# A change to a kernel

A Trainium2 kernel in raw Bass. Each change is traced through the code before it is run; then its result is given, and at the end why.

## The inputs

From the reference program:

~~~python
D_MODEL = 1024
BATCH = 1
SEQ = 1024
DEPTH = 1
BRANCH_WIDTH = D_MODEL // 2
HEAD_DIM = 64
N_BRANCH = 4
CONV_WIDTH_A = BRANCH_WIDTH
CONV_K = 3
NSA_HEADS = BRANCH_WIDTH // HEAD_DIM
NSA_KV_GROUPS = 2
NSA_REP = NSA_HEADS // NSA_KV_GROUPS
NSA_WIDTH = NSA_HEADS * HEAD_DIM
KV_WIDTH = NSA_KV_GROUPS * HEAD_DIM
CMP_BLOCK = 32
CMP_STRIDE = 16
SLC_BLOCK = 64
SLC_TOPN = 16
WIN = 512
Q_BLOCK = 128
NEG = -1e30
FORCE = 1e6
POOL_WINDOWS = (2, 4, 8, 16)
POOL_GROUPS = len(POOL_WINDOWS)
POOL_GROUP_DIM = BRANCH_WIDTH // POOL_GROUPS
POOL_WIDTH = BRANCH_WIDTH
SGU_CHUNK = 128
SGU_GROUPS = 4
SGU_WIDTH = BRANCH_WIDTH
SGU_GROUP_DIM = SGU_WIDTH // SGU_GROUPS
D_FF = 2816
FF_CONV_K = 3
RMS_EPS = 1e-6
IN_SPLITS = (CONV_WIDTH_A, CONV_WIDTH_A, CONV_WIDTH_A, NSA_WIDTH, 6 * KV_WIDTH, 3 * NSA_HEADS,
             POOL_WIDTH, 2 * SGU_WIDTH, N_BRANCH * D_MODEL)
N_IN = sum(IN_SPLITS)
kernel_name = 'hybrid_gated_parallel_mixer'
_drawn_inputs = setup_inputs
def setup_inputs(seed: int = 0) -> dict:
    key = jax.random.key(seed)
    k = jax.random.split(key, 20)
    f32 = jnp.float32
    nrm = lambda kk, shape: jax.random.normal(kk, shape, f32)
    L = DEPTH
    return {
        'x': nrm(k[0], (BATCH, SEQ, D_MODEL)),
        'norm1_g': 1.0 + 0.1 * nrm(k[1], (L, D_MODEL)),
        'w_in': nrm(k[2], (L, D_MODEL, N_IN)) * D_MODEL ** -0.5,
        'conv_a_w': nrm(k[3], (L, CONV_K, CONV_WIDTH_A)) * CONV_K ** -0.5,
        'qk_norm_g': 1.0 + 0.1 * nrm(k[4], (L, 4, HEAD_DIM)),
        'cmp_pe': 0.5 * nrm(k[5], (L, 2, CMP_BLOCK, HEAD_DIM)),
        'cmp_w1': nrm(k[6], (L, 2, CMP_BLOCK * HEAD_DIM, HEAD_DIM)) * (CMP_BLOCK * HEAD_DIM) ** -0.5,
        'cmp_w2': nrm(k[7], (L, 2, HEAD_DIM, HEAD_DIM)) * HEAD_DIM ** -0.5,
        'pool_w': nrm(k[8], (L, POOL_GROUPS, POOL_GROUP_DIM, POOL_GROUP_DIM)) * POOL_GROUP_DIM ** -0.5,
        'pool_scale': 1.0 + 0.1 * nrm(k[9], (L, POOL_WIDTH)),
        'sgu_norm_g': 1.0 + 0.1 * nrm(k[10], (L, SGU_WIDTH)),
        'sgu_w': nrm(k[11], (L, SGU_GROUPS, SGU_CHUNK, SGU_CHUNK)) * SGU_CHUNK ** -0.5,
        'sgu_b': 1.0 + 0.1 * nrm(k[12], (L, SGU_GROUPS, SGU_CHUNK)),
        'w_branch': nrm(k[13], (L, N_BRANCH, BRANCH_WIDTH, D_MODEL)) * BRANCH_WIDTH ** -0.5,
        'w_o': nrm(k[14], (L, D_MODEL, D_MODEL)) * D_MODEL ** -0.5,
        'norm2_g': 1.0 + 0.1 * nrm(k[15], (L, D_MODEL)),
        'w_up': nrm(k[16], (L, D_MODEL, 2 * D_FF)) * D_MODEL ** -0.5,
        'conv_ff_w': nrm(k[17], (L, FF_CONV_K, D_FF)) * FF_CONV_K ** -0.5,
        'w_down': nrm(k[18], (L, D_FF, D_MODEL)) * D_FF ** -0.5,
    }
def setup_inputs(seed=0):
    import zlib
    import numpy as np
    out = dict(_drawn_inputs(seed))
    spreads = {}
    factors = {'qk_norm_g': 8.0, 'sgu_norm_g': 2.76}
    for name, (base, spread) in spreads.items():
        noise = np.random.default_rng([zlib.crc32(name.encode()), seed]).standard_normal(out[name].shape)
        drawn = base * np.exp(spread * noise) if base else spread * noise
        out[name] = __import__('jax').numpy.asarray(drawn.astype(out[name].dtype))
    for name, factor in factors.items():
        out[name] = (out[name] * factor).astype(out[name].dtype)
    return out
~~~

## The kernel

This version passes the check below. Parts that the changes do not touch are left out, as marked.

~~~python
from contextlib import ExitStack
import numpy as np
import concourse.bass as bass
from concourse import mybir
ALU = mybir.AluOpType
ACT = mybir.ActivationFunctionType
F32 = mybir.dt.float32
F32R = mybir.dt.float32r
BF16 = mybir.dt.bfloat16
AX = mybir.AxisListType.X
P = 128
S = 1024
DM = 1024
BW = 512
HD = 64
GROUPS = 2
REP = 4
# ... lines 18 to 22 left out
EPS = 1e-6
NEG = -1e30
POOL_WINDOWS = (2, 4, 8, 16)
TT = S // P
KT = DM // P
BK = BW // P
# ... lines 29 to 37 left out
COL_GATE = COL_KV + 6 * KV
COL_POOL = COL_GATE + 3 * GROUPS * REP
COL_SGU = COL_POOL + BW
# ... lines 41 to 55 left out
class Chain:
    def __init__(self, eng, sem):
        self.eng, self.sem, self.n, self.base, self.at = eng, sem, 0, 0, 0
# ... lines 59 to 64 left out
        ins.then_inc(self.sem, 1)
        self.n += 1
    def wait(self):
        self.eng.wait_ge(self.sem, self.base + self.n)
# ... lines 69 to 75 stand in the diff
def after(eng, semaphore, base, n):
    if n > 0:
        eng.wait_ge(semaphore, base + n)
# ... lines 79 to 117 left out
        for n, last in enumerate(last_unit):
# ... lines 119 to 129 left out
def build(nc, x, norm1_g, w_in, conv_a_w, qk_norm_g, cmp_pe, cmp_w1, cmp_w2, pool_w, pool_scale,
# ... lines 131 to 141 left out
    with ExitStack() as ctx:
        def place(name, at_kb, shape, dt):
            return nc.alloc_sbuf_tensor_at(name, shape, dt, offset=SBUF_BASE + int(at_kb * KB))
        def sem(name):
            return ctx.enter_context(nc.semaphore(name))
        actT_h = place("actT_h", 0, [P, KT, S], F32R)
        actT_l = place("actT_l", 32, [P, KT, S], F32R)
        outb_h = place("outb_h", 64, [P, BK, S], F32R)
        outb_l = place("outb_l", 80, [P, BK, S], F32R)
        x_in = place("x_in", 64, [P, TT, DM], F32)
        w1 = place("w1", 72, [P, 2, L16, HD], F32)
        kcT = place("kcT", 88, [P, 2, S], F32)
        raw = place("raw", 96, [P, 2, 1024], F32)
# ... lines 155 to 163 left out
        qT = place("qT", 146, [P, REP, S], F32R)
        kAB = place("kAB", 162, [P, 4, S], F32R)
# ... lines 166 to 169 left out
        junk = place("junk", 162, [P, DM], F32)
# ... lines 171 to 176 left out
        ck2 = place("ck2", 187.25, [CW, HD], F32)
        ckd = place("ckd", 187.5, [CW, 2, 2, HD], F32)
        ring_h = place("ring_h", 104, [P, 2, 1024], F32R)
# ... lines 180 to 199 stand in the diff
        sgu_sq = place("sgu_sq", 200, [P, BW], F32)
        sgu_g = place("sgu_g", 160, [P, BW], F32)
        sgu_bias = place("sgu_bias", 162, [P, BK, P], F32)
# ... lines 203 to 205 left out
        sgu_u = place("sgu_u", 168, [P, BK, S], F32)
        sgu_vh = place("sgu_vh", 152, [P, 2, BW], F32R)
        sgu_vl = place("sgu_vl", 156, [P, 2, BW], F32R)
# ... lines 209 to 218 left out
        ffc = place("ffc", 88, [P, 2, S], F32)
# ... lines 220 to 239 left out
        ssq = small("ssq", [P, TT])
# ... lines 241 to 251 left out
        va = place("va", 202.25, [P, 4, TT], F32)
# ... lines 253 to 258 left out
        bank = ctx.enter_context(nc.psum_tensor("bank", [P, 8, HALF], F32))
        flat = bank[:, :, :].rearrange("p b n -> p (b n)")
        x_loaded = [sem(f"x_loaded{t}") for t in range(TT)]
# ... lines 262 to 267 left out
        sq_done = sem("sq_done")
# ... lines 269 to 317 left out
        mm_done = sem("mm_done")
        freed = sem("freed")
        sig_done = sem("sig_done")
        acc_done = sem("acc_done")
        convc_done = sem("convc_done")
        obh_done = sem("obh_done")
        obl_done = sem("obl_done")
        poolw_loaded = sem("poolw_loaded")
# ... lines 326 to 328 left out
        poolp_done = sem("poolp_done")
# ... lines 330 to 333 left out
        v_mm = sem("v_mm")
        gelu_done = sem("gelu_done")
        sguc_loaded = sem("sguc_loaded")
        sguw_masked = sem("sguw_masked")
        va_done = sem("va_done")
        vr_done = sem("vr_done")
# ... lines 340 to 344 left out
        vsl_done = sem("vsl_done")
        mix_mm = sem("mix_mm")
        mix_done = sem("mix_done")
# ... lines 348 to 354 stand in the diff
        ffc_done = sem("ffc_done")
        silu_done = sem("silu_done")
        ffh_done = sem("ffh_done")
# ... lines 358 to 366 left out
        w_in_k = w_in[0].rearrange("(k p) n -> p k n", p=P)
# ... lines 368 to 384 left out
        def _(sp):
            sp.dma_start(x_in[:, 0, :], x[0, 0:P, :]).then_inc(x_loaded[0], 16)
            sp.dma_start(norm1_b[:, :], norm1_g[0].partition_broadcast(P)).then_inc(norm_loaded, 16)
            for at, src, n in ((C_CA, conv_a_w[0].rearrange("j c -> (j c)"), 3 * BK),
                               (C_CF, conv_ff_w[0].rearrange("j c -> (j c)"), 3 * FT), (C_PS, pool_scale[0], BK)):
                sp.dma_start(chan_rows[at:at + n, :], src.rearrange("(k p) -> k p", p=P)).then_inc(const_loaded, 16)
# ... lines 391 to 393 left out
            for t in range(1, TT):
                sp.dma_start(x_in[:, t, :], x[0, t * P:(t + 1) * P, :]).then_inc(x_loaded[t], 16)
            sp.dma_start(gains[:, :, :].rearrange("p a d -> p (a d)"),
                         qk_norm_g[0].rearrange("a d -> (a d)").partition_broadcast(P)).then_inc(const2_loaded, 16)
            sp.dma_start(w2[:, :, :], cmp_w2[0].rearrange("j d e -> d j e")).then_inc(const2_loaded, 16)
            for g in range(GROUPS):
                if g:
                    sp.wait_ge(wpl_done, g * (SPLITS - len(POOL_SPLITS)))
                    sp.wait_ge(wpl_pool, g * len(POOL_SPLITS))
                for c in SPLIT_ORDER:
                    if c < 2:
                        sp.dma_start(raw_piece(c), w_in_k[:, 4 * c:4 * c + 4, COL_Q + g * QW:COL_Q + (g + 1) * QW]).then_inc(wp_loaded[c], 16)
                    elif c < 6:
                        if g and c == 2:
                            sp.wait_ge(qkT_done, g * TT)
# ... lines 409 to 413 left out
                    else:
                        sp.dma_start(graw[:, :, :], w_in_k[:, :, COL_GATE + g * GW:COL_GATE + (g + 1) * GW]).then_inc(wp_loaded[c], 16)
                if g == 0:
                    sp.wait_ge(xn_done, 4)
# ... lines 418 to 422 left out
            sp.wait_ge(wpl_done, GROUPS * (SPLITS - len(POOL_SPLITS)))
            def load(m, slot, dst, src):
                sp.wait_ge(pl_done, m + 1)
                sp.sem_inc(passed, 1)
                sp.dma_start(dst, src).then_inc(piece_loaded[slot], 16)
            def ring_piece(slot, k=KT):
                return raw[:, slot, 0:k * P].rearrange("p (k n) -> p k n", k=k)
            def load_merge(b, turn, m0):
# ... lines 431 to 433 left out
                for a in range(2):
                    load(turn * 4 + (m0 + 2 * a), 0, ring_piece(0), w_in_k[:, :, bass.ds(g0[a], P)])
                    load(turn * 4 + (m0 + 2 * a + 1), 1, ring_piece(1, BK), wb[:, :, bass.ds(y0[a], P)])
            def sp_value(v):
                return v if isinstance(v, int) else sp.snap(v)
            with sp.Fori(0, KT // 2) as t:
                load_merge(1, t, PIECE["merge1"])
            for c in range(3 * BK):
                col = (BW, 2 * BW, 0)[c % 3] + (c // 3) * P
# ... lines 443 to 454 stand in the diff
                load(PIECE["u"] + c, c % 2, ring_piece(c % 2), w_in_k[:, :, COL_SGU + c * P:COL_SGU + (c + 1) * P])
            with sp.Fori(0, KT // 2) as t:
                load_merge(3, t, PIECE["merge3"])
            for c in range(KT):
                load(PIECE["wo"] + c, c % 2, raw[:, c % 2, :], w_o[0, c * P:(c + 1) * P, :])
            sp.wait_ge(mgl_done, 1)
# ... lines 461 to 468 stand in the diff
                for c in range(4):
                    load(t * 4 + (PIECE["ff"] + c), c % 2, ring_piece(c % 2),
                         w_up[0].rearrange("(k p) n -> p k n", p=P)[:, :, bass.ds(cols[c], P)])
                for a in range(2):
                    sp.wait_ge(wdl_done, t * 2 + (a + 1))
                    sp.dma_start(wd_raw[:, a, :], w_down[0].rearrange("r n -> (r n)")[bass.ds(rows[a], P * DM)].rearrange("(p n) -> p n", p=P)).then_inc(wd_loaded[a], 16)
            for t in range(TT):
                sp.wait_ge(d_done, 2 + (FT // 2 - 1) * TT + t + 1)
                sp.dma_start(out[0, t * P:(t + 1) * P, :], x2[:, t, :]).then_inc(out_done, 16)
            sp.wait_ge(out_done, 16 * TT)
        @block.gpsimd
        def _(pool):
# ... lines 481 to 500 left out
            with pool.Fori(0, GROUPS) as g:
                for m, c in enumerate(POOL_SPLITS):
                    pool.wait_ge(wp_loaded[c], g * (16 * SPLIT_DMAS[c]) + 16 * SPLIT_DMAS[c])
                    pool.sem_inc(passed, 1)
# ... lines 505 to 509 left out
                for slot in slots:
# ... lines 511 to 520 left out
                    if slot["sum"] is not None:
                        i = slot["sum"]
                        pool.wait_ge(gated, g * NT + 3 * i + 3)
                        o = [o_gated[:, (3 * i + b) % 4, :] for b in range(3)]
                        nc.gpsimd.tensor_tensor(o[0], o[0], o[1], ALU.add).then_inc(pool_chain, 1)
# ... lines 526 to 535 stand in the diff
            pool.dma_start(sgu_w32[:, :, :], sgu_w[0].rearrange("g t s -> t g s")).then_inc(sguc_loaded, 16)
            pool.wait_ge(sguc_loaded, 48)
            nc.gpsimd.affine_select(out=sgu_w32[:, :, :], in_=sgu_w32[:, :, :], compare_op=ALU.is_ge, fill=0.0,
# ... lines 539 to 549 stand in the diff
                    act.wait_ge(xT_done, t)
                    nc.scalar.activation(actT_h[:, :, (t - 1) * P:t * P], turned_tile(0, t - 1), ACT.Copy).then_inc(xh_done, 1)
            with act.Fori(0, GROUPS) as g:
                for c in SPLIT_ORDER:
# ... lines 554 to 565 left out
                for t in range(TT + 1):
# ... lines 567 to 574 left out
                    if t < TT:
                        act.wait_ge(qa_done, g * TT + t + 1)
                        nc.scalar.activation(qr[:, :], qa[:, :], ACT.Sqrt).then_inc(qr_done, 1)
# ... lines 578 to 629 left out
            def high(m, slot, dst, src):
                act.wait_ge(piece_loaded[slot], (m // 2) * 16 + 16 if isinstance(m, int) else m)
                nc.scalar.activation(dst, src, ACT.Copy).then_inc(ph_done, 1)
            def high_ring(turn, per, m, c, slot):
# ... lines 634 to 645 stand in the diff
            high_ring(0, 4, 0, 0, 0)
            with act.Fori(0, KT // 2) as t:
                merge(1, t, PIECE["merge1"], CHUNK["merge1"], 0)
            for c in range(3 * BK):
                m, ck_ = PIECE["conv"] + c, CHUNK["conv"] + c
                high_ring(0, 4, m + 1, ck_ + 1, (c + 1) % 2)
                q = c // 3
                if c % 3 == 0:
                    act.wait_ge(mm_done, 2 + ck_ + 1)
                    if q >= 2:
                        act.wait_ge(freed, 4 + ck_ - 6 + 2)
                    nc.scalar.activation(conv_c[:, q % 2, :], flat[:, (ck_ % 4) * 1024:(ck_ % 4 + 1) * 1024], ACT.Copy).then_inc(convc_done, 1)
# ... lines 658 to 665 stand in the diff
                act.wait_ge(pooly_mm, q + 1)
                nc.scalar.activation(outb_h[:, q, :], flat[:, (2 + q % 2) * 1024:(3 + q % 2) * 1024], ACT.Copy,
# ... lines 668 to 680 stand in the diff
                act.wait_ge(poold_done, q + 1)
# ... lines 682 to 698 stand in the diff
                high_ring(0, 4, m + 1, ck_ + 1, (q + 1) % 2)
                act.wait_ge(mm_done, 2 + ck_ + 1)
                nc.scalar.activation(sgu_u[:, q, :], flat[:, (ck_ % 4) * 1024:(ck_ % 4 + 1) * 1024], ACT.Gelu).then_inc(u_done, 1)
            act.wait_ge(swT_done, 1)
            nc.scalar.activation(sgu_wh[:, :, :], bank[:, 4, :].rearrange("p (g t) -> p g t", g=BK), ACT.Copy).then_inc(swh_done, 1)
            act.wait_ge(acc_done, 2 + 3 * KT)
            act.wait_ge(vn_done, TT)
            for t in range(TT + 1):
                if t < TT:
                    if t >= 2:
                        act.wait_ge(mix_mm, t - 1)
                    nc.scalar.activation(sgu_vh[:, t % 2, :], sgu_v[:, t, :], ACT.Copy).then_inc(vsh_done, 1)
# ... lines 711 to 714 left out
            with act.Fori(0, KT // 2 - 1) as t:
                merge(3, t, PIECE["merge3"], CHUNK["merge3"], 3 * KT)
            merge(3, KT // 2 - 1, PIECE["merge3"], CHUNK["merge3"], 3 * KT, last=True)
            act.wait_ge(mm_done, 2 + CHUNK["ff"])
            for k in range(KT):
                act.wait_ge(acc_done, 2 + 3 * KT + k + 1)
                nc.scalar.activation(actT_h[:, k, :], merged[:, k, :], ACT.Copy).then_inc(mgh_done, 1)
                high(PIECE["wo"] + k, k % 2, wo_h[:, k, :], raw[:, k % 2, :])
            high_ring(0, 4, PIECE["ff"], CHUNK["ff"], 0)
            def sum_of_squares(t):
                act.wait_ge(x2_done, t + 1)
                if t:
                    act.wait_ge(sq_done, TT + t)
                nc.scalar.activation(junk2[:, :], x2[:, t, :], ACT.Square, accum_out=ssq[:, t:t + 1]).then_inc(sq_done, 1)
            def root(t0, t1, count):
                act.wait_ge(xa_done, TT + count)
                nc.scalar.activation(x2a[:, 1, t0:t1], x2a[:, 0, t0:t1], ACT.Sqrt).then_inc(xr_done, 1)
# ... lines 732 to 734 left out
            for t in range(TT):
# ... lines 736 to 739 left out
                nc.scalar.activation(actT_h[:, :, t * P:(t + 1) * P], turned_tile(4, t), ACT.Copy).then_inc(xh_done, 1)
            def ff(turn, last=False):
                m0, c0 = PIECE["ff"], CHUNK["ff"]
                for a in range(2):
                    high_ring(turn, 4, m0 + 2 * a + 1, c0 + 2 * a + 1, 1)
                    act.wait_ge(mm_done, turn * 4 + (2 + c0 + 2 * a + 1))
# ... lines 746 to 756 left out
                    act.wait_ge(freed, turn * 4 + (4 + c0 + 2 * a + 2))
# ... lines 758 to 763 left out
        def _(dve):
            ch = Chain(dve, dve_chain)
            def inverse_root(a, root, y, t, n, root_done, count):
                dve.wait_ge(root_done, count)
                ch.link(nc.vector.reciprocal(y, root))
                ch.link(nc.vector.tensor_tensor(t, y, y, ALU.mult))
                ch.link(nc.vector.tensor_tensor(t, t, a, ALU.mult))
                ch.link(nc.vector.tensor_scalar(t, t, -0.5, 1.5, ALU.mult, ALU.add))
                ch.link(nc.vector.tensor_tensor(y, y, t, ALU.mult))
            dve.sem_inc(freed, 4)
            dve.sem_inc(pl_done, 2)
            dve.sem_inc(wdl_done, 2)
            dve.sem_inc(acc_done, 2)
            dve.sem_inc(d_done, 2)
# ... lines 778 to 781 left out
            for t in range(TT + 2):
                xs = xa[:, t % 2, :]
                if t < TT:
                    dve.wait_ge(sq_done, t + 1)
                    nc.vector.tensor_scalar(xs[:, 0:1], ssq[:, t:t + 1], 1.0 / DM, EPS, ALU.mult, ALU.add).then_inc(xa_done, 1)
# ... lines 787 to 808 left out
            with dve.Fori(0, GROUPS) as g:
# ... lines 810 to 814 left out
                for t in range(TT + 1):
                    if t < TT:
# ... lines 817 to 827 left out
                        nc.vector.tensor_scalar(qa[:, :], qt[:, :], 1.0 / HD, EPS, ALU.mult, ALU.add).then_inc(qa_done, 1)
# ... lines 829 to 852 left out
                def compressed(step):
                    if step == 1:
# ... lines 855 to 861 left out
                        nc.vector.tensor_scalar(qa[0:NCMP, 0:1], qt[0:NCMP, 0:1], 1.0 / HD, EPS, ALU.mult, ALU.add).then_inc(c_dve, 1)
# ... lines 863 to 875 left out
                last = None
                for slot in slots:
                    for at, n, r0, heads, c, w in slot["pieces"]:
                        dve.wait_ge(rows_done, g * PIECES + at + 1)
                        after(dve, shift_done, g * NT, n - MAXIMA + 1)
                        nc.vector.tensor_reduce(nmx[:, n % MAXIMA, c // HALF, r0:r0 + heads],
                                                bank[:, at % 2, 0:heads * w].rearrange("p (r n) -> p r n", r=heads),
                                                AX, ALU.max, negate=True).then_inc(max_done, 1)
# ... lines 884 to 889 left out
                    last = slot["unit"]
# ... lines 891 to 913 left out
                ch.leave(GROUPS)
            def low(turn, per, m, dst, src, hi):
                dve.wait_ge(ph_done, turn * per + (m + 1))
# ... lines 917 to 927 stand in the diff
                        o = sig[:, a, h * HALF:(h + 1) * HALF]
                        nc.vector.tensor_tensor(o, o, bank[:, 2 * (2 * a + 1) + h, :], ALU.mult).then_inc(freed, 1)
                    dve.wait_ge(freed, turn * 4 + (4 + c0 + 2 * a + 2))
                    dst = merged[:, bass.ds(turn * 2 + a, 1), :].rearrange("p a n -> p (a n)")
                    if b == 1:
                        nc.vector.tensor_copy(dst, sig[:, a, :]).then_inc(acc_done, 1)
                    else:
                        nc.vector.tensor_tensor(dst, dst, sig[:, a, :], ALU.add).then_inc(acc_done, 1)
            def own(semaphore, value):
                dve.wait_ge(semaphore, value)
            low_ring(0, 0, 0)
            with dve.Fori(0, KT // 2) as t:
                merge(1, t, PIECE["merge1"], CHUNK["merge1"], 0)
            ch.link(nc.vector.memset(conv_u[:, :, 0:2], 0.0))
            for c in range(3 * BK):
                m, ck_ = PIECE["conv"] + c, CHUNK["conv"] + c
                q = c // 3
                low_ring(0, m + 1, (c + 1) % 2)
                ps = flat[:, (ck_ % 4) * 1024:(ck_ % 4 + 1) * 1024]
                u_, o_ = conv_u[:, q % 2, :], conv_o[:, q % 2, :]
                if c % 3 == 1:
                    dve.wait_ge(convc_done, q + 1)
                    dve.wait_ge(mm_done, 2 + ck_ + 1)
                    for h in range(2):
                        nc.vector.tensor_tensor(u_[:, 2 + h * HALF:2 + (h + 1) * HALF], conv_c[:, q % 2, h * HALF:(h + 1) * HALF],
                                                ps[:, h * HALF:(h + 1) * HALF], ALU.mult).then_inc(freed, 1)
                    own(freed, 4 + ck_ + 1)
                    taps = [chan[:, C_CA + j * BK + q:C_CA + j * BK + q + 1] for j in range(3)]
                    if q >= 2:
                        dve.wait_ge(obl_done, q - 1)
                    ch.link(nc.vector.tensor_scalar(o_, u_[:, 0:S], taps[0], None, ALU.mult))
                    ch.link(nc.vector.scalar_tensor_tensor(o_, u_[:, 1:S + 1], taps[1], o_, ALU.mult, ALU.add))
                    ch.link(nc.vector.scalar_tensor_tensor(o_, u_[:, 2:S + 2], taps[2], o_, ALU.mult, ALU.add))
                if c % 3 == 2:
                    dve.wait_ge(mm_done, 2 + ck_ + 1)
# ... lines 963 to 972 stand in the diff
                ch.link(nc.vector.tensor_scalar(pool_inv[:, q, :], pool_t16[:, :], float(w), None, ALU.min))
            ch.link(nc.vector.reciprocal(pool_inv[:, :, :], pool_inv[:, :, :]))
            ch.link(nc.vector.memset(pool_p[:, :, 0:16], 0.0))
            ch.link(nc.vector.memset(pool_s[:, :, 0:16], 0.0))
            def pool_low(q):
                dve.wait_ge(obh_done, BK + q + 1)
                nc.vector.scalar_tensor_tensor(outb_l[:, q, :], flat[:, (2 + q % 2) * 1024:(3 + q % 2) * 1024],
# ... lines 980 to 994 stand in the diff
                    ch.link(nc.vector.tensor_tensor(nxt[:, 16:], cur_[:, 16:], cur_[:, 16 - shift:S + 16 - shift], ALU.add))
                    cur_, shift, k = nxt, shift * 2, k + 1
                p_ = pool_p[:, q % 2, 16:]
                if q >= 1:
                    dve.wait_ge(pooldl_done, q)
                ch.link(nc.vector.scalar_tensor_tensor(pool_d[:, :], cur_[:, 16:], 1.0 / w, p_, ALU.mult, ALU.subtract))
                ch.link(nc.vector.tensor_tensor(pool_t16[:, :], cur_[:, 16:32], pool_inv[:, q, :], ALU.mult))
# ... lines 1002 to 1025 stand in the diff
                dve.sem_inc(freed, 1)
            dve.wait_ge(swh_done, 1)
            nc.vector.tensor_tensor(sgu_wl[:, :, :], bank[:, 4, :].rearrange("p (g t) -> p g t", g=BK),
                                    sgu_wh[:, :, :].bitcast(F32), ALU.subtract).then_inc(swl_done, 1)
            own(vn_done, TT)
            for t in range(TT + 1):
                if t < TT:
                    dve.wait_ge(vsh_done, t + 1)
                    nc.vector.tensor_tensor(sgu_vl[:, t % 2, :], sgu_v[:, t, :], sgu_vh[:, t % 2, :].bitcast(F32),
                                            ALU.subtract).then_inc(vsl_done, 1)
                if t >= 1:
                    k, o = t - 1, sgu_m[(t - 1) % 2][:, :, :]
                    dve.wait_ge(mix_mm, k + 1)
                    if k >= 2:
                        own(obl_done, 2 * BK + k - 1)
                    ch.link(nc.vector.tensor_tensor(o, bank[:, 6 + k % 2, :].rearrange("p (g t) -> p g t", g=BK),
                                                    sgu_bias[:, :, :], ALU.add))
                    nc.vector.tensor_tensor(o, o, sgu_u[:, :, k * P:(k + 1) * P], ALU.mult).then_inc(mix_done, 1)
                    dve.wait_ge(obh_done, 2 * BK + k + 1)
                    nc.vector.tensor_tensor(outb_l[:, :, k * P:(k + 1) * P], o, outb_h[:, :, k * P:(k + 1) * P].bitcast(F32),
                                            ALU.subtract).then_inc(obl_done, 1)
            with dve.Fori(0, KT // 2 - 1) as t:
                merge(3, t, PIECE["merge3"], CHUNK["merge3"], 3 * KT)
            merge(3, KT // 2 - 1, PIECE["merge3"], CHUNK["merge3"], 3 * KT, last=True)
            own(acc_done, 2 + 4 * KT)
            for k in range(KT):
                dve.wait_ge(mgh_done, k + 1)
                nc.vector.tensor_tensor(actT_l[:, k, :], merged[:, k, :], actT_h[:, k, :].bitcast(F32), ALU.subtract).then_inc(mgl_done, 1)
                low(0, 4, PIECE["wo"] + k, wo_l[:, k, :], raw[:, k % 2, :], wo_h[:, k, :])
            low_ring(0, PIECE["ff"], 0)
            def normed(t):
                if t >= 2:
                    dve.wait_ge(xT_done, TT + t - 1)
# ... lines 1059 to 1065 stand in the diff
            def second_norm(t0, t1, count):
                dve.wait_ge(sq_done, TT + t1)
                nc.vector.tensor_scalar(x2a[:, 0, t0:t1], ssq[:, t0:t1], 1.0 / DM, EPS, ALU.mult, ALU.add).then_inc(xa_done, 1)
                inverse_root(x2a[:, 0, t0:t1], x2a[:, 1, t0:t1], x2a[:, 2, t0:t1], x2a[:, 3, t0:t1], t1 - t0, xr_done, TT + count)
# ... lines 1070 to 1075 left out
            for t in range(TT):
# ... lines 1077 to 1083 left out
                nc.vector.tensor_tensor(actT_l[:, :, cols], turned_tile(4, t), actT_h[:, :, cols].bitcast(F32),
                                        ALU.subtract).then_inc(xl_done, 1)
            ch.link(nc.vector.memset(ffg[:, :, 0:2], 0.0))
            def add_down(turn):
                for t in range(TT):
                    dve.wait_ge(d_mm, (turn - 1) * TT + (t + 1))
                    nc.vector.tensor_tensor(x2[:, t, :], x2[:, t, :], flat[:, (2 + t % 2) * 1024:(3 + t % 2) * 1024],
                                            ALU.add).then_inc(d_done, 1)
            def ff(turn, last=False):
                m0, c0 = PIECE["ff"], CHUNK["ff"]
                for a in range(2):
                    low_ring(turn, m0 + 2 * a + 1, 1)
                    dve.wait_ge(gcopy_done, turn * 2 + (a + 1))
                    dve.sem_inc(freed, 1)
# ... lines 1098 to 1103 left out
                    nc.vector.scalar_tensor_tensor(o_, g_[:, 2:S + 2], taps[2], o_, ALU.mult, ALU.add).then_inc(ffc_done, 1)
# ... lines 1105 to 1114 left out
                    dve.wait_ge(mm_done, turn * 4 + (2 + c0 + 2 * a + 2))
                    nc.vector.tensor_tensor(o_, o_, flat[:, 1024:2048], ALU.mult).then_inc(freed, 1)
# ... lines 1117 to 1127 left out
        def _(pe):
# ... lines 1129 to 1142 left out
            with pe.Fori(0, GROUPS) as g:
# ... lines 1144 to 1151 left out
                for t in range(TT):
# ... lines 1153 to 1155 left out
                    for k in range(KT):
# ... lines 1157 to 1161 left out
                        first, last = k == 0, k == KT - 1
# ... lines 1163 to 1178 left out
                def compressed(step, part=None):
# ... lines 1180 to 1187 left out
                    elif step == 1:
                        pe.wait_ge(c_act, g * 3 + 1)
                        pe.wait_ge(const2_loaded, 32)
                        pe.sem_inc(passed, 1)
# ... lines 1192 to 1194 left out
                    else:
                        pe.wait_ge(c_dve, g * 3 + 3)
                        pe.sem_inc(passed, 1)
# ... lines 1198 to 1220 left out
                def scores(u, n, j):
# ... lines 1222 to 1226 left out
                    if kind == "cmp":
                        pe.sem_inc(passed, 1)
# ... lines 1229 to 1241 left out
                def values(u, n, j):
# ... lines 1243 to 1246 left out
                    pe.sem_inc(passed, 1)
# ... lines 1248 to 1259 left out
                for slot in slots:
# ... lines 1261 to 1272 left out
                    if slot["turn"] is not None:
# ... lines 1274 to 1276 left out
                        pe.sem_inc(passed, 1)
# ... lines 1278 to 1301 left out
                return ins
            def chunk(turn, m, c, slot, k_tiles, ah, al, tile, normed_tiles=False):
                pe.wait_ge(pl_done, turn * 4 + (2 + m + 1))
# ... lines 1305 to 1313 stand in the diff
            pe.sem_inc(mm_done, 2)
            with pe.Fori(0, KT // 2) as t:
                merge(t, PIECE["merge1"], CHUNK["merge1"], 0)
            for c in range(3 * BK):
                chunk(0, PIECE["conv"] + c, CHUNK["conv"] + c, c % 2, KT, actT_h, actT_l, (CHUNK["conv"] + c) % 4)
            with pe.Fori(0, KT // 2) as t:
                merge(t, PIECE["merge0"], CHUNK["merge0"], BK)
            def pool_product(q):
# ... lines 1322 to 1328 stand in the diff
                    cols = slice(h * HALF, (h + 1) * HALF)
                    o = bank[:, 2 * (2 + q % 2) + h, :]
                    nc.tensor.matmul(o, pool_wh[:, q, :], pool_dh[:, cols], start=True, stop=False)
# ... lines 1332 to 1357 stand in the diff
            pe.wait_ge(sguw_masked, 1)
            pe.wait_ge(freed, 4 + CHUNK["merge3"])
            for g4 in range(BK):
# ... lines 1361 to 1374 left out
            with pe.Fori(0, KT // 2) as t:
                merge(t, PIECE["merge3"], CHUNK["merge3"], 2 * BK + TT)
# ... lines 1377 to 1384 left out
            for k in range(KT):
                pe.wait_ge(mgl_done, k + 1)
                pe.wait_ge(pl_done, 2 + PIECE["wo"] + k + 1)
                if k == 0:
                    pe.wait_ge(freed, 4 + CHUNK["ff"])
# ... lines 1390 to 1418 left out
            def ff(turn):
                m0, c0 = PIECE["ff"], CHUNK["ff"]
                for c in range(4):
                    if not (isinstance(turn, int) and turn == 0 and c < 2):
                        pe.wait_ge(freed, turn * 4 + (4 + c0 + c - 1))
# ... lines 1424 to 1448 left out
~~~

## The check

Each version is built for the chip and then run in the instruction-level simulator with its race detector on. The run must end, and the outputs must be finite and agree with the reference within bounds. A version can fail by a data race, a semaphore race, a deadlock, NaN or inf, wrong values, a read of memory that it has not written, or a refusal by the build. The simulator fills memory that was never written with NaN and refuses most reads of bytes that still belong to an earlier tile.

## Change 1, to the kernel above

~~~diff
--- before.py
+++ after.py
@@ -69,7 +69,7 @@
     def link(self, ins):
         self.mark(ins)
         self.wait()
-STAGES = (("merge1", 16, 16), ("conv", 12, 12), ("merge0", 16, 16), ("pool", 4, 4), ("v", 4, 0), ("merge2", 16, 16),
+STAGES = (("merge1", 16, 16), ("conv", 12, 12), ("merge0", 16, 16), ("v", 4, 0), ("pool", 4, 4), ("merge2", 16, 16),
           ("u", 4, 4), ("merge3", 16, 16), ("wo", 8, 0), ("ff", 2 * FT, 2 * FT))
 PIECE = {name: sum(n for _, n, _ in STAGES[:i]) for i, (name, _, _) in enumerate(STAGES)}
 CHUNK = {name: sum(n for _, _, n in STAGES[:i]) for i, (name, _, _) in enumerate(STAGES)}
@@ -180,20 +180,21 @@
         ring_l = place("ring_l", 112, [P, 2, 1024], F32R)
         merged = place("merged", 120, [P, KT, S], F32)
         x2 = place("x2", 120, [P, TT, DM], F32)
-        sig = place("sig", 152, [P, 2, S], F32)
+        sig_all = place("sig_all", 152, [P, 2, S], F32)
         conv_c = place("conv_c", 160, [P, 2, S], F32)
         conv_u = place("conv_u", 168, [P, 2, S + 2], F32)
         conv_o = place("conv_o", 176.25, [P, 2, S], F32)
-        pool_p = place("pool_p", 160, [P, 2, S + 16], F32)
-        pool_s = place("pool_s", 168.25, [P, 2, S + 16], F32)
-        pool_d = place("pool_d", 176.5, [P, S], F32)
-        pool_dh = place("pool_dh", 180.5, [P, S], F32R)
-        pool_dl = place("pool_dl", 184.5, [P, S], F32R)
-        pool_w32 = place("pool_w32", 188.5, [P, BK, P], F32)
-        pool_wh = place("pool_wh", 190.5, [P, BK, P], F32R)
-        pool_wl = place("pool_wl", 192.5, [P, BK, P], F32R)
-        pool_inv = place("pool_inv", 194.5, [P, BK, 16], F32)
-        pool_t16 = place("pool_t16", 194.75, [P, 16], F32)
+        sig_0 = place("sig_0", 184.25, [P, 2, S], F32)
+        pool_p = place("pool_p", 152, [P, 2, S + 16], F32)
+        pool_s = place("pool_s", 160.25, [P, 2, S + 16], F32)
+        pool_d = place("pool_d", 168.5, [P, S], F32)
+        pool_w32 = place("pool_w32", 168.5, [P, BK, P], F32)
+        pool_dh = place("pool_dh", 172.5, [P, S], F32R)
+        pool_dl = place("pool_dl", 176.5, [P, S], F32R)
+        pool_wl = place("pool_wl", 180.5, [P, BK, P], F32R)
+        pool_wh = place("pool_wh", 200, [P, BK, P], F32R)
+        pool_inv = place("pool_inv", 182.5, [P, BK, 16], F32)
+        pool_t16 = place("pool_t16", 182.75, [P, 16], F32)
         wv_h = place("wv_h", 152, [P, KT, BW], F32R)
         wv_l = place("wv_l", 168, [P, KT, BW], F32R)
         sgu_v = place("sgu_v", 184, [P, TT, BW], F32)
@@ -348,7 +349,6 @@
         u_done = sem("u_done")
         mgh_done = sem("mgh_done")
         mgl_done = sem("mgl_done")
-        x2_loaded = sem("x2_loaded")
         wo_mm = sem("wo_mm")
         x2_done = sem("x2_done")
         gcopy_done = sem("gcopy_done")
@@ -443,12 +443,13 @@
                 load(PIECE["conv"] + c, c % 2, ring_piece(c % 2), w_in_k[:, :, col:col + P])
             with sp.Fori(0, KT // 2) as t:
                 load_merge(0, t, PIECE["merge0"])
+            for c in range(4):
+                load(PIECE["v"] + c, c % 2, raw[:, c % 2, :].rearrange("p (k n) -> p k n", k=2),
+                     w_in_k[:, 2 * c:2 * c + 2, COL_SGU + BW:COL_SGU + 2 * BW])
+            sp.wait_ge(v_mm, TT)
             sp.dma_start(pool_w32[:, :, :], pool_w[0].rearrange("g c d -> c g d")).then_inc(poolw_loaded, 16)
             for c in range(BK):
                 load(PIECE["pool"] + c, c % 2, ring_piece(c % 2), w_in_k[:, :, COL_POOL + c * P:COL_POOL + (c + 1) * P])
-            for c in range(4):
-                load(PIECE["v"] + c, c % 2, raw[:, c % 2, :].rearrange("p (k n) -> p k n", k=2),
-                     w_in_k[:, 2 * c:2 * c + 2, COL_SGU + BW:COL_SGU + 2 * BW])
             with sp.Fori(0, KT // 2) as t:
                 load_merge(2, t, PIECE["merge2"])
             for c in range(BK):
@@ -461,8 +462,7 @@
             sp.dma_start(norm2_b[:, :], norm2_g[0].partition_broadcast(P)).then_inc(norm_loaded, 16)
             for t in range(TT):
                 sp.wait_ge(mgl_done, t + 1)
-                sp.dma_start(x2[:, t, :], x[0, t * P:(t + 1) * P, :]).then_inc(x2_loaded, 16)
-                sp.wait_ge(x2_loaded, 16 * (t + 1))
+                sp.dma_start(x2[:, t, :], x[0, t * P:(t + 1) * P, :]).then_inc(x_loaded[t], 16)
             with sp.Fori(0, FT // 2) as t:
                 cols = [sp.snap((t * 2 + a) * P + up * D_FF) for a in range(2) for up in range(2)]
                 rows = [sp.snap(t * (2 * P * DM) + a * P * DM) for a in range(2)]
@@ -526,10 +526,10 @@
                         pool.wait_ge(pool_chain, g * TT + i + 1)
                         nc.gpsimd.tensor_tensor(o[0], o[0], o[2], ALU.add).then_inc(summed, 1)
                 pool.wait_ge(ol_done, g * TT + TT)
-            pool.wait_ge(mm_done, 2 + CHUNK["pool"])
+            pool.wait_ge(v_mm, TT)
             nc.gpsimd.iota(pool_t16[:, :], pattern=[[1, 16]], base=1, channel_multiplier=0,
                            allow_small_or_imprecise_dtypes=True).then_inc(iota_done, 1)
-            pool.wait_ge(v_mm, TT)
+            pool.wait_ge(obl_done, 2 * BK)
             pool.dma_start(sgu_g[:, :], sgu_norm_g[0].partition_broadcast(P)).then_inc(sguc_loaded, 16)
             pool.dma_start(sgu_bias[:, :, :].rearrange("p g t -> p (g t)"),
                            sgu_b[0].rearrange("g t -> (g t)").partition_broadcast(P)).then_inc(sguc_loaded, 16)
@@ -539,11 +539,16 @@
                                     base=0, pattern=[[0, BK], [-1, P]], channel_multiplier=1).then_inc(sguw_masked, 1)
         @block.scalar
         def _(act):
+            def input_squares(t):
+                act.wait_ge(x_loaded[t], 16)
+                if t:
+                    act.wait_ge(sq_done, t)
+                nc.scalar.activation(junk[:, :], x_in[:, t, :], ACT.Square, accum_out=ssq[:, t:t + 1]).then_inc(sq_done, 1)
+            input_squares(0)
             for t in range(TT + 1):
+                if t + 1 < TT:
+                    input_squares(t + 1)
                 if t < TT:
-                    act.wait_ge(x_loaded[t], 16)
-                    nc.scalar.activation(junk[:, :], x_in[:, t, :], ACT.Square,
-                                         accum_out=ssq[:, t:t + 1]).then_inc(sq_done, 1)
                     act.wait_ge(xa_done, t + 1)
                     nc.scalar.activation(xa[:, t % 2, 1:2], xa[:, t % 2, 0:1], ACT.Sqrt).then_inc(xr_done, 1)
                 if t >= 1:
@@ -634,12 +639,16 @@
                 act.wait_ge(piece_loaded[slot], turn * (per // 2 * 16) + (m // 2 * 16 + 16))
                 act.wait_ge(mm_done, turn * per + (c + 1))
                 nc.scalar.activation(ring_h[:, slot, :], raw[:, slot, :], ACT.Copy).then_inc(ph_done, 1)
-            def merge(b, turn, m0, c0, t0, last=False):
+            def merge(b, turn, m0, c0, t0, last=False, beside=None, beside_at=0):
+                sig = sig_0 if b == 0 else sig_all
                 for a in range(2):
                     for p in (2 * a, 2 * a + 1):
                         if not (last and p == 3):
-                            high_ring(turn, 4, m0 + p + 1, c0 + p + 1, (p + 1) % 2)
+                            nxt = m0 + p + 1 + (4 if b == 0 and beside and p == 3 else 0)
+                            high_ring(turn, 4, nxt, c0 + p + 1, (p + 1) % 2)
                         if p == 2 * a:
+                            if beside and a == beside_at:
+                                beside()
                             act.wait_ge(mm_done, turn * 4 + (2 + c0 + p + 1))
                             act.wait_ge(acc_done, turn * 2 + (t0 + a + 1))
                             nc.scalar.activation(sig[:, a, :], flat[:, p * 1024:(p + 1) * 1024], ACT.Sigmoid).then_inc(sig_done, 1)
@@ -658,8 +667,18 @@
                 if c % 3 == 2:
                     act.wait_ge(freed, 4 + ck_ + 1)
                     nc.scalar.activation(outb_h[:, q, :], conv_o[:, q % 2, :], ACT.Copy).then_inc(obh_done, 1)
-            with act.Fori(0, KT // 2) as t:
+            def value_weights():
+                for c in range(4):
+                    high(PIECE["v"] + c, c % 2, wv_h[:, 2 * c:2 * c + 2, :], raw[:, c % 2, :].rearrange("p (k n) -> p k n", k=2))
+            with act.Fori(0, KT // 2 - 1) as t:
                 merge(0, t, PIECE["merge0"], CHUNK["merge0"], KT)
+            merge(0, KT // 2 - 1, PIECE["merge0"], CHUNK["merge0"], KT, beside=value_weights, beside_at=1)
+            act.wait_ge(acc_done, 2 + 2 * KT)
+            for t in range(TT):
+                act.wait_ge(v_mm, t + 1)
+                nc.scalar.activation(sgu_v[:, t, :], bank[:, t, :], ACT.Gelu).then_inc(gelu_done, 1)
+            act.wait_ge(va_done, 1)
+            nc.scalar.activation(va[:, 1, :], va[:, 0, :], ACT.Sqrt).then_inc(vr_done, 1)
             act.wait_ge(poolw_loaded, 16)
             nc.scalar.activation(pool_wh[:, :, :], pool_w32[:, :, :], ACT.Copy).then_inc(poolw_h, 1)
             def pool_out(q):
@@ -668,13 +687,10 @@
                                      scale=chan[:, C_PS + q:C_PS + q + 1]).then_inc(obh_done, 1)
             for q in range(BK):
                 m, ck_ = PIECE["pool"] + q, CHUNK["pool"] + q
-                if q < BK - 1:
-                    high_ring(0, 4, m + 1, ck_ + 1, (q + 1) % 2)
+                high_ring(0, 4, m + 1, ck_ + 1, (q + 1) % 2)
                 act.wait_ge(mm_done, 2 + ck_ + 1)
                 if q >= 2:
                     act.wait_ge(poold_done, q - 1)
-                if q == 0:
-                    act.wait_ge(acc_done, 2 + 2 * KT)
                 nc.scalar.activation(pool_p[:, q % 2, 16:], flat[:, (q % 2) * 1024:(q % 2 + 1) * 1024], ACT.Copy).then_inc(poolp_done, 1)
                 if q >= 1:
                     pool_out(q - 1)
@@ -682,17 +698,8 @@
                 if q >= 1:
                     act.wait_ge(pooly_mm, q)
                 nc.scalar.activation(pool_dh[:, :], pool_d[:, :], ACT.Copy).then_inc(pooldh_done, 1)
-            pool_out(BK - 1)
-            act.wait_ge(obl_done, 2 * BK)
-            for c in range(4):
-                high(PIECE["v"] + c, c % 2, wv_h[:, 2 * c:2 * c + 2, :], raw[:, c % 2, :].rearrange("p (k n) -> p k n", k=2))
-            high_ring(0, 4, PIECE["merge2"], CHUNK["merge2"], 0)
-            for t in range(TT):
-                act.wait_ge(v_mm, t + 1)
-                nc.scalar.activation(sgu_v[:, t, :], bank[:, t, :], ACT.Gelu).then_inc(gelu_done, 1)
-            act.wait_ge(va_done, 1)
-            nc.scalar.activation(va[:, 1, :], va[:, 0, :], ACT.Sqrt).then_inc(vr_done, 1)
-            with act.Fori(0, KT // 2) as t:
+            merge(2, 0, PIECE["merge2"], CHUNK["merge2"], 2 * KT, beside=lambda: pool_out(BK - 1))
+            with act.Fori(1, KT // 2) as t:
                 merge(2, t, PIECE["merge2"], CHUNK["merge2"], 2 * KT)
             for q in range(BK):
                 m, ck_ = PIECE["u"] + q, CHUNK["u"] + q
@@ -917,11 +924,14 @@
                 nc.vector.tensor_tensor(dst, src, hi.bitcast(F32), ALU.subtract).then_inc(pl_done, 1)
             def low_ring(turn, m, slot):
                 low(turn, 4, m, ring_l[:, slot, :], raw[:, slot, :], ring_h[:, slot, :])
-            def merge(b, turn, m0, c0, t0, last=False):
+            def merge(b, turn, m0, c0, t0, last=False, beside=None, beside_at=0):
+                sig = sig_0 if b == 0 else sig_all
                 for a in range(2):
                     low_ring(turn, m0 + 2 * a + 1, 1)
+                    if beside and a == beside_at:
+                        beside()
                     if not (last and a == 1):
-                        low_ring(turn, m0 + 2 * a + 2, 0)
+                        low_ring(turn, m0 + 2 * a + 2 + (4 if b == 0 and beside and a == 1 else 0), 0)
                     dve.wait_ge(sig_done, turn * 2 + (t0 + a + 1))
                     dve.wait_ge(mm_done, turn * 4 + (2 + c0 + 2 * a + 2))
                     for h in range(2):
@@ -963,10 +973,20 @@
                     nc.vector.tensor_tensor(o_, o_, ps, ALU.mult).then_inc(freed, 1)
                     dve.wait_ge(obh_done, q + 1)
                     nc.vector.tensor_tensor(outb_l[:, q, :], o_, outb_h[:, q, :].bitcast(F32), ALU.subtract).then_inc(obl_done, 1)
-            with dve.Fori(0, KT // 2) as t:
+            def value_weights():
+                for c in range(4):
+                    low(0, 4, PIECE["v"] + c, wv_l[:, 2 * c:2 * c + 2, :], raw[:, c % 2, :].rearrange("p (k n) -> p k n", k=2),
+                        wv_h[:, 2 * c:2 * c + 2, :])
+            with dve.Fori(0, KT // 2 - 1) as t:
                 merge(0, t, PIECE["merge0"], CHUNK["merge0"], KT)
+            merge(0, KT // 2 - 1, PIECE["merge0"], CHUNK["merge0"], KT, beside=value_weights, beside_at=1)
+            for t in range(TT):
+                dve.wait_ge(gelu_done, t + 1)
+                ch.link(nc.vector.tensor_tensor(sgu_sq[:, :], sgu_v[:, t, :], sgu_v[:, t, :], ALU.mult))
+                ch.link(nc.vector.tensor_reduce(va[:, 3, t:t + 1], sgu_sq[:, :], AX, ALU.add))
+            nc.vector.tensor_scalar(va[:, 0, :], va[:, 3, :], 1.0 / BW, EPS, ALU.mult, ALU.add).then_inc(va_done, 1)
+            inverse_root(va[:, 0, :], va[:, 1, :], va[:, 2, :], va[:, 3, :], TT, vr_done, 1)
             dve.wait_ge(poolw_h, 1)
-            own(obl_done, BK)
             nc.vector.tensor_tensor(pool_wl[:, :, :], pool_w32[:, :, :], pool_wh[:, :, :].bitcast(F32), ALU.subtract).then_inc(poolw_l, 1)
             dve.wait_ge(iota_done, 1)
             for q, w in enumerate(POOL_WINDOWS):
@@ -980,15 +1000,11 @@
                                                chan[:, C_PS + q:C_PS + q + 1], outb_h[:, q, :].bitcast(F32),
                                                ALU.mult, ALU.subtract).then_inc(obl_done, 1)
             for q, w in enumerate(POOL_WINDOWS):
-                if q < BK - 1:
-                    low_ring(0, PIECE["pool"] + q + 1, (q + 1) % 2)
+                low_ring(0, PIECE["pool"] + q + 1, (q + 1) % 2)
+                dve.wait_ge(poolp_done, q + 1)
+                dve.sem_inc(freed, 1)
                 if q >= 1:
                     pool_low(q - 1)
-                dve.wait_ge(poolp_done, q + 1)
-                if q == 0:
-                    dve.sem_inc(freed, 1)
-                else:
-                    dve.sem_inc(freed, 1)
                 cur_, shift, k = pool_p[:, q % 2, :], 1, 0
                 while shift < w:
                     nxt = pool_s[:, k % 2, :]
@@ -1002,24 +1018,13 @@
                 nc.vector.tensor_tensor(pool_d[:, 0:16], pool_t16[:, :], p_[:, 0:16], ALU.subtract).then_inc(poold_done, 1)
                 dve.wait_ge(pooldh_done, q + 1)
                 nc.vector.tensor_tensor(pool_dl[:, :], pool_d[:, :], pool_dh[:, :].bitcast(F32), ALU.subtract).then_inc(pooldl_done, 1)
-            pool_low(BK - 1)
-            own(obl_done, 2 * BK)
-            for c in range(4):
-                low(0, 4, PIECE["v"] + c, wv_l[:, 2 * c:2 * c + 2, :], raw[:, c % 2, :].rearrange("p (k n) -> p k n", k=2),
-                    wv_h[:, 2 * c:2 * c + 2, :])
-            low_ring(0, PIECE["merge2"], 0)
-            for t in range(TT):
-                dve.wait_ge(gelu_done, t + 1)
-                ch.link(nc.vector.tensor_tensor(sgu_sq[:, :], sgu_v[:, t, :], sgu_v[:, t, :], ALU.mult))
-                ch.link(nc.vector.tensor_reduce(va[:, 3, t:t + 1], sgu_sq[:, :], AX, ALU.add))
-            nc.vector.tensor_scalar(va[:, 0, :], va[:, 3, :], 1.0 / BW, EPS, ALU.mult, ALU.add).then_inc(va_done, 1)
-            inverse_root(va[:, 0, :], va[:, 1, :], va[:, 2, :], va[:, 3, :], TT, vr_done, 1)
+            merge(2, 0, PIECE["merge2"], CHUNK["merge2"], 2 * KT, beside=lambda: pool_low(BK - 1))
+            with dve.Fori(1, KT // 2) as t:
+                merge(2, t, PIECE["merge2"], CHUNK["merge2"], 2 * KT)
             dve.wait_ge(sguc_loaded, 48)
             for t in range(TT):
                 nc.vector.scalar_tensor_tensor(sgu_v[:, t, :], sgu_v[:, t, :], va[:, 2, t:t + 1], sgu_g[:, :],
                                                ALU.mult, ALU.mult).then_inc(vn_done, 1)
-            with dve.Fori(0, KT // 2) as t:
-                merge(2, t, PIECE["merge2"], CHUNK["merge2"], 2 * KT)
             for q in range(BK):
                 low_ring(0, PIECE["u"] + q + 1, (q + 1) % 2)
                 dve.wait_ge(u_done, q + 1)
@@ -1059,7 +1064,7 @@
                 nc.vector.scalar_tensor_tensor(xn2[:, t % 2, :], x2[:, t, :], x2a[:, 2, t:t + 1], norm2_b[:, :],
                                                ALU.mult, ALU.mult).then_inc(xn_done, 1)
             def residual(t):
-                dve.wait_ge(x2_loaded, 16 * (t + 1))
+                dve.wait_ge(x_loaded[t], 32)
                 dve.wait_ge(wo_mm, t + 1)
                 b = 2 * (t % 4) if t < 4 else 2 * (t % 2)
                 nc.vector.tensor_tensor(x2[:, t, :], x2[:, t, :], flat[:, b * HALF:(b + 2) * HALF], ALU.add).then_inc(x2_done, 1)
@@ -1305,9 +1310,11 @@
                 pe.wait_ge(freed, turn * 4 + (c + 1))
                 product(k_tiles, lambda k: ring_h[:, slot, k * P:(k + 1) * P], lambda k: ring_l[:, slot, k * P:(k + 1) * P],
                         ah, al, 2 * tile, normed_tiles).then_inc(mm_done, 1)
-            def merge(turn, m0, c0, branch_ready):
+            def merge(turn, m0, c0, branch_ready, beside=None):
                 for a in range(2):
                     chunk(turn, m0 + 2 * a, c0 + 2 * a, 0, KT, actT_h, actT_l, 2 * a)
+                    if beside and a == 0:
+                        beside()
                     if branch_ready:
                         pe.wait_ge(obl_done, branch_ready)
                     chunk(turn, m0 + 2 * a + 1, c0 + 2 * a + 1, 1, BK, outb_h, outb_l, 2 * a + 1)
@@ -1322,7 +1329,7 @@
                 pe.wait_ge(poolw_l, 1)
                 pe.wait_ge(pooldl_done, q + 1)
                 if q < 2:
-                    pe.wait_ge(freed, 4 + CHUNK["pool"] - 2 + q + 1)
+                    pe.wait_ge(gelu_done, TT)
                 else:
                     pe.wait_ge(obl_done, BK + q - 1)
                 for h in range(2):
@@ -1332,26 +1339,26 @@
                     nc.tensor.matmul(o, pool_wh[:, q, :], pool_dl[:, cols], start=False, stop=False)
                     ins = nc.tensor.matmul(o, pool_wl[:, q, :], pool_dh[:, cols], start=False, stop=True)
                 ins.then_inc(pooly_mm, 1)
-            for q in range(BK):
-                ready = CHUNK["pool"] + q - (4 if q < 2 else 2)
-                pe.wait_ge(freed, 4 + ready + 1)
-                chunk(0, PIECE["pool"] + q, CHUNK["pool"] + q, q % 2, KT, actT_h, actT_l, q % 2)
-                if q >= 1:
-                    pool_product(q - 1)
-            pool_product(BK - 1)
             pe.wait_ge(pl_done, 2 + PIECE["v"] + 4)
-            pe.wait_ge(freed, 4 + CHUNK["merge2"])
             for t in range(TT):
-                if t >= 4:
-                    pe.wait_ge(obl_done, 2 * BK)
+                pe.wait_ge(freed, 4 + CHUNK["pool"] - (2 if t < 4 else 0))
                 for k in range(KT):
                     xh, xl = (a[:, k, t * P:(t + 1) * P] for a in (actT_h, actT_l))
                     nc.tensor.matmul(bank[:, t, :], xh, wv_h[:, k, :], start=k == 0, stop=False)
                     nc.tensor.matmul(bank[:, t, :], xh, wv_l[:, k, :], start=False, stop=False)
                     ins = nc.tensor.matmul(bank[:, t, :], xl, wv_h[:, k, :], start=False, stop=k == KT - 1)
                 ins.then_inc(v_mm, 1)
-            pe.wait_ge(gelu_done, TT)
-            with pe.Fori(0, KT // 2) as t:
+            for q in range(BK):
+                if q < 2:
+                    pe.wait_ge(gelu_done, 2 * (q + 1))
+                else:
+                    pe.wait_ge(freed, 4 + CHUNK["pool"] + q - 1)
+                chunk(0, PIECE["pool"] + q, CHUNK["pool"] + q, q % 2, KT, actT_h, actT_l, q % 2)
+                if q >= 1:
+                    pool_product(q - 1)
+            pe.wait_ge(freed, 4 + CHUNK["merge2"])
+            merge(0, PIECE["merge2"], CHUNK["merge2"], 2 * BK, beside=lambda: pool_product(BK - 1))
+            with pe.Fori(1, KT // 2) as t:
                 merge(t, PIECE["merge2"], CHUNK["merge2"], 2 * BK)
             for q in range(BK):
                 chunk(0, PIECE["u"] + q, CHUNK["u"] + q, q % 2, KT, actT_h, actT_l, q)
~~~

### Trace

1. The hunks in order:
 - STAGES swaps "v" and "pool", which changes PIECE and CHUNK.
 - SBUF: `sig` becomes `sig_all` (152) and `sig_0` (184.25); the pool tensors move to 152–182.8, and `pool_wh` goes to 200.
 - `x2_loaded` is dropped; the x2 reload and `residual` use `x_loaded[t]` up to 32.
 - SP: the v loads move ahead, then `sp.wait_ge(v_mm, TT)`, then `pool_w32` and the pool loads.
 - GpSimd: iota waits on v_mm; the SGU constants wait on obl_done 2*BK.
 - ACT: input squares run one tile ahead; `merge` gains `beside`; value weights go inside the last merge0 turn, GELU after it, and pool_out(3) inside merge2 turn 0.
 - DVE: same shape; the `own(obl_done, BK)` and `own(obl_done, 2 * BK)` waits go, and v normalisation moves after merge2.
 - PE: v products stand before pool, with new waits on `freed` and `gelu_done`; pool_product(3) sits inside merge2.

2. Numbers. PIECE: merge1 0, conv 16, merge0 28, v 44, pool 48, merge2 52. CHUNK: merge1 0, conv 16, merge0 28, v 44 (no chunks), pool 44, merge2 48.

3. Placement, in KiB. `wv_h` is 152–168, `wv_l` 168–184, `sig_0` 184.25–192.25, `sgu_v` 184–200. Does the value-weight write inside merge0 hit the live sigmoid? `sig = sig_0 if b == 0` on both engines keeps it above 184.25. `conv_o` ends at 184.25, so it does not touch `sig_0`. GELU writes over `sig_0`, but ACT first waits `acc_done, 2 + 2 * KT` = 18, all sixteen sums of merge1 and merge0. That closes the overlap.

4. Does `wv_l` overwrite `conv_o` and `conv_u` without the dropped `own(obl_done, BK)`? PE in merge0 waits obl_done BK before its branch chunks, and DVE waits those chunks' mm_done in every earlier turn. The order is inherited from there.

5. Pool region. `pool_p` is 152–160.125, `pool_s` 160.25–168.375, `pool_d` 168.5–172.5, sharing its start with `pool_w32` (2 KiB). Pool weights load after v_mm 8, when the PE has finished with wv. DVE reads `pool_w32` for pool_wl before it writes pool_d, and pool_d comes after several linked operations. Chain waits alone do not name poolw_l, but this is reached only later; the ring order is examined first.

6. Index of the piece after the v block. In the last merge0 turn (turn 3) ACT runs a=0: piece 41, sigmoid, piece 42. For a=1, p=2: `high_ring` for piece 43, then `beside()` makes pieces 44–47. At p=3, `nxt = m0 + p + 1 + 4` = 36, so turn 3 gives piece 12+36 = 48. The load wait is 3*32 + 18*16+16 = 400, and piece 48 is the 25th of slot 0: 25*16 = 400. The mm_done wait is 12+28+4+1-0 with c = 32: 45, chunk 42 done. The indices agree.

7. Order on DVE in that same turn. For a=1: `low_ring(turn, m0 + 2 * a + 1, 1)` is piece 43, then `beside()` is pieces 44–47, then `low_ring(turn, m0 + 2 * a + 2 + (4 ...), 0)` is piece 48, waiting ph_done 12+36+1 = 49. Only after it come the sig_done and mm_done waits and the two products that do `.then_inc(freed, 1)`. `last` is False here, so the low_ring is not skipped.

8. Who supplies ph_done 49? Pieces 0–47 give 48 increments. The 49th is ACT's copy of piece 48, which needs piece_loaded[0] = 400. Slot 0 pieces 0, 2, ..., 46 are 24 loads, 384. The missing 16 come only from SP's `load(PIECE["pool"] + 0, ...)`.

9. What stands before that load on SP? `sp.wait_ge(v_mm, TT)`, that is 8, directly after the four v loads. SP executes its waits in program order, so neither `pool_w32` nor piece 48 is issued below v_mm 8.

10. Can the PE reach v_mm 8? It waits pl_done 2+44+4 = 50: 2 plus pieces 0–47, the last four of which DVE supplies in its beside. For t = 0..3 it waits `freed, 4 + CHUNK["pool"] - 2` = 46. For t = 4..7 it waits 4+44 = 48.

11. Count of `freed`. Base 4; merge1 adds 4 turns × 4 = 16 (20); conv adds 3 per q, 12 in all (32), matching `own(freed, 4 + ck_ + 1)`; merge0 turns 0–2 add 12 (44); turn 3 a=0 adds 2 (46). The last two come from a=1, behind DVE's wait in step 7. So v tiles 0–3 run, v_mm stops at 4, and tile 4 waits for 48 with 46 present.

12. Could another engine raise `freed` or let DVE pass? Every printed increment of `freed` is on DVE. ACT's sigmoid for a=1 comes before its high_ring of piece 48, so it is done, but DVE cannot use it yet: it is held at the earlier wait for ph_done 49. The cycle is closed: SP (v_mm 8) on PE (freed 48) on DVE (ph_done 49) on ACT (piece_loaded[0] 400) on SP. No schedule affects it, since each wait is a threshold on a blocked producer.

13. Do the earlier v pieces get through? Piece 46 needs pl_done 47, lows through 44; DVE gives it. Piece 47 likewise after 45. The halt is therefore exactly at piece 48, not earlier.

14. Remaining places, briefly. Input squares: t+1 is computed before tile t's root, each guarded by its own x_loaded and the previous sq_done. x_loaded[t] goes 16 then 32, the second increment long after the first wait. The merge2 sigmoid over `pool_p` follows pool_out(3), which waits pooly_mm 4, hence pooldl_done 4. The pool-stage accesses and the later norm are never reached.

15. Weighing: the four-way cycle is certain on every schedule and comes before any pool or merge2 access. The overlaps in steps 3 and 4 close, and step 5's question lies beyond the stop. The forecast is that the run halts with the PE at v tile 4, in the last turn of merge0.

Verdict before the run: it deadlocks (chance of passing: 3 in 100).

### Result

The version deadlocked.

~~~text
DeadlockException: Deadlock detected!
simulate(): machine quiescent with 42 timeline(s) still parked — deadlock:
  core 0 I-2107: parked on SemWait { wait: SyncWait { sync_type: semaphore, id: 167, ant_name: Some("piece_loaded0"), wait_mode: sem_ge_imm, wait_value: Some(400), wait_reg: None }, receive_overhead_ns: 4 }
  core 0 I-357: parked on SemWait { wait: SyncWait { sync_type: semaphore, id: 187, ant_name: Some("v_mm"), wait_mode: sem_ge_imm, wait_value: Some(8), wait_reg: None }, receive_overhead_ns: 0 }
  core 0 I-4535: parked on SemWait { wait: SyncWait { sync_type: semaphore, id: 169, ant_name: Some("ph_done"), wait_mode: sem_ge_imm, wait_value: Some(49), wait_reg: None }, receive_overhead_ns: 7 }
  core 0 I-8735: parked on SemWait { wait: SyncWait { sync_type: semaphore, id: 172, ant_name: Some("freed"), wait_mode: sem_ge_imm, wait_value: Some(48), wait_reg: None }, receive_overhead_ns: 29 }
[cut]
~~~

## Trying a fix

Steps 7 to 12 already found this cycle: piece_loaded0 400 is ACT before piece 48, v_mm 8 SP, ph_done 49 DVE, freed 48 PE. Only the pool_w32 load needs v_mm 8, since it lands on wv_l, so piece 48, bound for raw, can be loaded before that wait.

~~~diff
--- before.py
+++ after.py
@@ -447,7 +447,8 @@
                 load(PIECE["v"] + c, c % 2, raw[:, c % 2, :].rearrange("p (k n) -> p k n", k=2),
                      w_in_k[:, 2 * c:2 * c + 2, COL_SGU + BW:COL_SGU + 2 * BW])
+            load(PIECE["pool"], 0, ring_piece(0), w_in_k[:, :, COL_POOL:COL_POOL + P])
             sp.wait_ge(v_mm, TT)
             sp.dma_start(pool_w32[:, :, :], pool_w[0].rearrange("g c d -> c g d")).then_inc(poolw_loaded, 16)
-            for c in range(BK):
+            for c in range(1, BK):
                 load(PIECE["pool"] + c, c % 2, ring_piece(c % 2), w_in_k[:, :, COL_POOL + c * P:COL_POOL + (c + 1) * P])
             with sp.Fori(0, KT // 2) as t:
~~~

Piece 48 then needs only pl_done 49, given by the low part of piece 46, so ACT reaches ph_done 49 and DVE raises freed to 48. Piece order and counts stay. Piece 49 is first wanted after GELU, past v_mm 8. No space is added. The remaining risk is a fault the halt hid: pool_d is written over pool_w32 with no wait on poolw_l, besides left-out placements and merge2. The chance stays moderately high. Chance of passing: 77 in 100.

The patched version passed the check.

The run confirms that the cycle is gone and that no second fault shows in the simulator; the patched version was not run on a chip. It cures the fault: the wait for `v_mm` still guards the `pool_w32` load, and no order is added. Nothing of the change is given up. Deferring the prefetch of piece 48 on both ACT and DVE until after merge0 would also do, at the cost of that prefetch.

## Why change 1 failed

Each engine's stream meets its waits in program order, so a load that a prefetch needs may not stand behind a result that the prefetching engines still owe. The rule comes from the code. Before the change SP's queue held no `v_mm` wait. The Trainium skill's "Debugging Trainium Hangs" names unsatisfiable semaphore waits as a hang cause, so a chip would hang too (not run).

The trace in hindsight. The verdict before the run was right. Steps 7 to 12 decided it: they name all four parked waits with their values before the run, and their count of `freed` holds. The message also bears out step 13, that the run gets as far as piece 48. Step 5 left open the order of the `pool_w32` read against the `pool_d` write; the patched version keeps those lines and passes in the simulator. The deciding steps rest on printed lines.

To carry over. When a stage is moved and its first prefetch is hoisted into the end of the previous stage, check on the loading queue that no wait for a later result stands before that load, and follow that result back to what the prefetching engines still owe.
